# A change to a kernel

A Trainium2 kernel in raw Bass. Each change is traced through the code before it is run; then its result is given, and at the end why.

## The inputs

From the reference program:

~~~python
D_MODEL = 1024
BATCH = 1
SEQ = 1024
DEPTH = 1
CHUNK = 64
HEAD_DIM = 64
A_HEADS = 8
A_KV_HEADS = 2
A_GROUP = A_HEADS // A_KV_HEADS
WINDOW = 128
WINDOW_CHUNKS = WINDOW // CHUNK
BAND = WINDOW_CHUNKS * CHUNK
B_HEADS = 4
B_V_DIM = 2 * HEAD_DIM
Q_BLOCK = 128
A_Q = A_HEADS * HEAD_DIM
A_KV = A_KV_HEADS * HEAD_DIM
B_QK = B_HEADS * 2 * HEAD_DIM
B_V = B_HEADS * B_V_DIM
D_MIX = A_Q + B_V
D_IN = A_Q + 2 * A_KV + 2 * B_QK + B_V
SPLITS = [A_Q, A_Q + A_KV, A_Q + 2 * A_KV, A_Q + 2 * A_KV + B_QK, A_Q + 2 * A_KV + 2 * B_QK]
N_BUCKETS = 32
MAX_DISTANCE = 128
D_FF = 2816
CONV_WIDTH = 3
D_PLE = 256
NEG_INF = -1e30
EPS = 1e-6
kernel_name = 'hybrid_swa_sink_diffattn_convffn_block'
_drawn_inputs = setup_inputs
def setup_inputs(seed: int = 0) -> dict:
    key = jax.random.key(seed)
    ks = jax.random.split(key, 20)
    f32 = jnp.float32
    nrm = lambda k, shp, sc: jax.random.normal(k, shp, f32) * sc
    return {
        'x': nrm(ks[0], (BATCH, SEQ, D_MODEL), 1.0),
        'p': nrm(ks[1], (DEPTH, BATCH, SEQ, D_PLE), 1.0),
        'w_in': nrm(ks[2], (DEPTH, D_MODEL, D_IN), D_MODEL ** -0.5),
        'w_out': nrm(ks[3], (DEPTH, D_MIX, D_MODEL), D_MIX ** -0.5),
        'sinks': nrm(ks[4], (DEPTH, A_HEADS), 0.5),
        'lambda_q': nrm(ks[5], (DEPTH, 2, HEAD_DIM), 0.1),
        'lambda_k': nrm(ks[6], (DEPTH, 2, HEAD_DIM), 0.1),
        'subln_gain': 1.0 + nrm(ks[7], (DEPTH, B_V_DIM), 0.02),
        'rel_bias': nrm(ks[8], (N_BUCKETS, A_HEADS + B_HEADS), 0.5),
        'norm_mix': 1.0 + nrm(ks[9], (DEPTH, D_MODEL), 0.02),
        'norm_ffn': 1.0 + nrm(ks[10], (DEPTH, D_MODEL), 0.02),
        'norm_ple': 1.0 + nrm(ks[11], (DEPTH, D_MODEL), 0.02),
        'w_ffn_in': nrm(ks[12], (DEPTH, D_MODEL, 2 * D_FF), D_MODEL ** -0.5),
        'conv_w': nrm(ks[13], (DEPTH, CONV_WIDTH, D_FF), CONV_WIDTH ** -0.5),
        'conv_b': nrm(ks[14], (DEPTH, D_FF), 0.01),
        'w_ffn_out': nrm(ks[15], (DEPTH, D_FF, D_MODEL), D_FF ** -0.5),
        'w_ple': nrm(ks[16], (DEPTH, D_PLE, D_MODEL), D_PLE ** -0.5),
        'w_ple_gate': nrm(ks[17], (DEPTH, D_MODEL, D_MODEL), D_MODEL ** -0.5),
        'norm_final': 1.0 + nrm(ks[18], (D_MODEL,), 0.02),
    }
def setup_inputs(seed=0):
    import zlib
    import numpy as np
    out = dict(_drawn_inputs(seed))
    spreads = {}
    factors = {'sinks': 64.0,
     'subln_gain': 5.159,
     'norm_mix': 2.819,
     'norm_ffn': 4.352,
     'norm_ple': 64.0,
     'conv_b': 25.338,
     'norm_final': 8.444}
    for name, (base, spread) in spreads.items():
        noise = np.random.default_rng([zlib.crc32(name.encode()), seed]).standard_normal(out[name].shape)
        drawn = base * np.exp(spread * noise) if base else spread * noise
        out[name] = __import__('jax').numpy.asarray(drawn.astype(out[name].dtype))
    for name, factor in factors.items():
        out[name] = (out[name] * factor).astype(out[name].dtype)
    return out
~~~

## The kernel

This version passes the check below. Parts that the changes do not touch are left out, as marked.

~~~python
import math
from contextlib import ExitStack
import numpy as np
import concourse.bass as bass
from concourse import mybir
F32 = mybir.dt.float32
F32R = mybir.dt.float32r
ALU = mybir.AluOpType
ACT = mybir.ActivationFunctionType
AX = mybir.AxisListType
P = 128
D = 1024
SEQ = 1024
KD = D // P
NT = SEQ // P
CHUNK = 64
NCH = SEQ // CHUNK
HD = 64
# ... lines 19 to 26 left out
Q_SCALE = HD ** -0.5
QA0, KA0, VA0 = 0, 512, 640
QB0, KB0, VB0 = 768, 1280, 1792
HALF = 512
# ... lines 31 to 48 left out
def build(nc, x, p, w_in, w_out, sinks, lambda_q, lambda_k, subln_gain, rel_bias, norm_mix, norm_ffn,
          norm_ple, w_ffn_in, conv_w, conv_b, w_ffn_out, w_ple, w_ple_gate, norm_final, onehot,
          out, bias_rows, mix_a, mix_b):
    ctx = ExitStack()
    early = ExitStack()
    attn = ExitStack()
    late = ExitStack()
    def sb(stack, name, shape, dt=F32):
        return stack.enter_context(nc.sbuf_tensor(name, shape, dt))
# ... lines 58 to 61 left out
    first = ExitStack()
    act_t = sb(first, "act_t", [P, 2, KD, SEQ], F32R)
    first.close()
    act_f = sb(ctx, "act_f", [P, 2 * KD * SEQ])
# ... lines 66 to 68 left out
    ps = ctx.enter_context(nc.psum_tensor("ps", [P, 8, HALF], F32))
    psf = ps[:, :, :].rearrange("p b n -> p (b n)")
    k_a = sb(attn, "k_a", [P, 2, SEQ], F32R)
    v_a = sb(attn, "v_a", [P, 2 * NT, 2, P], F32R)
    w_raw = sb(attn, "w_raw", [P, KD, P])
    wq = sb(attn, "wq", [P, 12 * D], F32R)
    w_sl = wq[:, 0:4 * D].rearrange("p (s l k n) -> p s l k n", s=2, l=2, k=KD)
    qk = wq[:, 4 * D:12 * D].rearrange("p (s u l n) -> p s u l n", s=2, u=2, l=2)
# ... lines 77 to 79 left out
    lamt = sb(attn, "lamt", [P, 8])
    farc = sb(attn, "farc", [P, BH])
    x_in = sb(early, "x_in", [P, 2, D])
    xs0 = sb(early, "xs0", [P, 2, D])
    g_mix = sb(early, "g_mix", [P, D])
    wv_raw = sb(early, "wv_raw", [P, 2, KD, P])
    prow = sb(early, "prow", [P, P])
    oneh = sb(early, "oneh", [NB, NREL])
    relb = sb(early, "relb", [NB, AH + BH])
    brow = sb(early, "brow", [AH + BH, NREL])
# ... lines 90 to 95 stand in the diff
    bias_a = sb(attn, "bias_a", [P, 2, 2, P])
    g_sub = sb(attn, "g_sub", [P, P])
    o_sb = sb(attn, "o_sb", [P, 2, P])
# ... lines 99 to 112 stand in the diff
    xs = sb(late, "xs", [P, 2, D])
    g_ffn = sb(late, "g_ffn", [P, D])
    a_buf = sb(late, "a_buf", [P, D + 8])
    conv = sb(late, "conv", [P, D])
    gel = sb(late, "gel", [P, D])
    more = sb(late, "more", [P, 2 * D + HALF], F32R)
    late.close()
    other = ExitStack()
    raw_f = sb(other, "raw_f", [P, 3 * D])
    hx = sb(other, "hx", [P, NT, D], F32R)
# ... lines 123 to 125 left out
    other.close()
    def bits(ap):
        return ap.bitcast(F32)
    def wo(k, part):
        if k < 2:
            return act_t[:, part, 2 + k, :]
        at = {4: (0, 1), 5: (2, 3), 6: (4, 5), 2: (11, 12), 3: (13, 14), 7: (10, 15)}[k][part] * D
        return wbuf[:, at:at + D]
    HALF_X = slice(0, HALF), slice(HALF, SEQ)
# ... lines 135 to 143 left out
    def w_half(f, gate, half):
        return w_tile(f, gate)[:, HALF_X[half]]
# ... lines 146 to 173 left out
    x_blk = [[act_f[:, l * KD * SEQ + k * SEQ + HALF * hf:l * KD * SEQ + k * SEQ + HALF * (hf + 1)]
# ... lines 175 to 188 left out
    def wg_raw(r):
        return act_f[:, (KD + r) * SEQ:(KD + r + 1) * SEQ]
# ... lines 191 to 208 left out
    names = """a_stored ident_ready cols_in cols_t onehot_in brow_t brow_ready brow_out bias_in consts_in
    consts_ready consts_scaled gain_in sq0 ms0 pow0 xs0_ready tr0 xhi0 xlo0 wv_hi wv_lo vproj vhi vlo vshift
    w_loaded w_hi w_lo unit_done unit_hi unit_lo
    a_scores a_logits a_exp a_probs a_turned a_thi a_tlo a_pv a_ohi a_olo
# ... lines 213 to 219 left out
    S = type("S", (), sems)
    def ring(name, n):
        return [ctx.enter_context(nc.semaphore(f"{name}{k}")) for k in range(n)]
    x_loaded, wv_loaded, p_loaded = ring("x_loaded", 4), ring("wv_loaded", NF // 2), ring("p_loaded", 2)
    raw_loaded = ring("raw_loaded", 3)
    b_stored = ring("b_stored", 2)
    x_again = ring("x_again", NT)
    tiles = [[(KA0, P)]]
    for s in range(2):
        for u in range(2):
            tiles.append([(QA0 + HD * (2 * s + u), HD), (QA0 + HD * (4 + 2 * s + u), HD)])
    for hh in range(BH):
        tiles.append([(QB0 + P * hh, P)])
# ... lines 233 to 246 stand in the diff
        ms = (n - 5, n - 4) if n % NT == 1 else (n - 4,)
        return tuple(m for m in ms if 0 <= m < NBS)
    def y_bank(n, m):
        at = 5 * HALF + P * ((n - 1) % NT + 1 if n <= NBS else 0) + P * (m - turned_with(n)[0])
        return psf[:, at:at + P]
    C_ROWS = 2
    C_FROM = 22
    VIA_DRAM = 2 * NT
    def c_units(n):
        if n < C_FROM:
# ... lines 257 to 261 left out
    def c_bank(c):
        return c % 2 if c > NBS - C_FROM else 0
    O_ROWS = (4, 5, 6, 2, 3, 7)
    WO_ORDER = (0, 1) + O_ROWS
    WO_SPLITS = {20: (0,), 21: (1,), 25: (2,), 26: (3,), NBS: (4,), NBS + 2: (5,), NBS + 3: (6,)}
    def mix_dst(m, part):
        hh, i = m // NT, m % NT
        if m < VIA_DRAM:
            return mst[:, m % 2, part, 0:P]
        return act_t[:, part, 4 + hh, i * P:(i + 1) * P]
# ... lines 272 to 285 stand in the diff
        return src.rearrange("p (c q) -> p c q", q=CHUNK) if 1 <= u // 2 <= 4 else src
    def unit_scale(j):
        if j == 0 or (j > 4 and j % 2 == 0):
            return None
        return Q_SCALE if j <= 4 else -Q_SCALE
    def far_view(w):
        return psf[:, HALF:5 * HALF].rearrange("p (m x) -> p m x", m=2)[:, :, 0:w]
    def unit_bank(u):
        return u % 2 if u < FIRST_UNITS else 0
    w_in_v = w_in.rearrange("(k p) n -> p k n", p=P)
# ... lines 296 to 300 left out
    def _(sp):
# ... lines 302 to 317 left out
        for j in range(2):
            sp.dma_start(lqk[:, j], row(lambda_q[j], HD)).then_inc(S.consts_in, 16)
            sp.dma_start(lqk[:, 2 + j], row(lambda_k[j], HD)).then_inc(S.consts_in, 16)
# ... lines 321 to 323 left out
        def load_w(j):
            if j == 0:
                sp.wait_ge(S.wv_lo, 3)
            else:
                sp.wait_ge(S.w_lo, j)
            at = 0
            for c, n in tiles[j]:
                sp.dma_start(w_raw[:, :, at:at + n], w_in_v[:, :, c:c + n]).then_inc(S.w_loaded, 16)
                at += n
        for t in range(2, NT):
            sp.wait_ge(S.xs0_ready, t - 1)
            sp.dma_start(x_in[:, t % 2, :], x[t * P:(t + 1) * P, :]).then_inc(x_loaded[t % 2], 16)
            if t == 2:
                load_w(0)
        sp.wait_ge(S.brow_ready, 1)
        sp.dma_start(bias_rows, bass.AP(brow[:, :].tensor, brow[:, :].offset,
                                        [list(brow[:, :].ap[0]), [0, P], [1, NREL]])).then_inc(S.brow_out, 16)
        load_w(1)
        load_w(2)
# ... lines 343 to 351 left out
                         ).then_inc(S.bias_in, 16)
        for s in range(2):
            for g in range(2):
                for hh in range(2):
                    sp.dma_start(bias_a[HD * hh:HD * hh + HD, s, g, :],
                                 bass.AP(bias_rows.tensor, (4 * g + 2 * s + hh) * pitch + REL0 - HD,
                                         [[NREL - 1, HD], [1, P]])).then_inc(S.bias_in, 16)
        sp.dma_start(g_sub[:, :], row(subln_gain, P)).then_inc(S.bias_in, 16)
        sp.wait_ge(S.vlo, NT)
# ... lines 361 to 375 stand in the diff
                for e in range(2):
                    at = P * (2 * g + e)
                    sp.dma_start(bits(act_t[HD * e:HD * e + HD, l, kt, :]).rearrange("d (t q) -> d t q", q=P),
                                 mix_a[st * NT:(st + 1) * NT, :, l, at:at + P].rearrange("t d q -> d t q")
                                 ).then_inc(done, 16)
        def mix_b_back(hh, done):
            for l in range(2):
                sp.dma_start(bits(act_t[:, l, 4 + hh, :]).rearrange("d (i q) -> d i q", q=P),
                             mix_b[hh * NT:(hh + 1) * NT, :, l, :].rearrange("i d q -> d i q")).then_inc(done, 16)
        def residual(t):
            sp.dma_start(h[:, t, :], x[t * P:(t + 1) * P, :]).then_inc(x_again[t], 16)
        def load_wo(j):
            k = WO_ORDER[j]
            if j >= 3:
                sp.wait_ge(S.wo_lo, j - 2)
            sp.dma_start(raw[:, j % 3, :], w_out[k * P:(k + 1) * P, :]).then_inc(raw_loaded[j % 3], 16)
        for n in range(VIA_DRAM):
            sp.wait_ge(S.b_ylo, n + 1)
            sp.dma_start(mix_b[n], bits(mst[:, n % 2])).then_inc(b_stored[n % 2], 16)
# ... lines 395 to 401 stand in the diff
        sp.wait_ge(S.unit_done, NUNIT)
        mix_a_back(0, S.mix_c)
        mix_a_back(1, S.mix_c)
        sp.wait_ge(S.w_lo, NTILE)
        residual(0)
        residual(1)
        sp.wait_ge(b_stored[0], 16 * (VIA_DRAM // 2))
        sp.wait_ge(b_stored[1], 16 * (VIA_DRAM // 2))
        mix_b_back(0, S.mix_45)
# ... lines 411 to 432 left out
        def store_u(f):
# ... lines 434 to 439 left out
            else:
                sp.wait_ge(S.u_st, 112 * q + 16)
                sp.dma_start(u_ops[1, q], u_buf(f)[:, 0:HALF]).then_inc(S.u_st, 16)
                sp.dma_start(u_ops[6, q], u_buf(f)[:, HALF:SEQ]).then_inc(S.u_st, 16)
# ... lines 444 to 471 left out
        def load_b(n, q):
# ... lines 473 to 475 left out
            half = n % 2 if n <= 2 else n - 3
            sp.dma_start(res[n][q], w_ffn_out[f * P:(f + 1) * P, HALF * (1 - half if n <= 2 else half):
                                              HALF * (2 - half if n <= 2 else half + 1)]).then_inc(wv_loaded[q], 16)
# ... lines 479 to 552 left out
    def _(pool):
# ... lines 554 to 568 left out
        for n in range(NBS):
            o, st = o_t[:, :], 16 + 3 * (n % 2)
# ... lines 571 to 575 left out
            link(nc.gpsimd.tensor_scalar(stat[:, st + 1:st + 2], stat[:, st:st + 1], 1.0 / P, EPS, ALU.mult, ALU.add))
            link(nc.gpsimd.tensor_tensor(stat[:, st + 2:st + 3], stat[:, st + 1:st + 2], stat[:, 63:64], ALU.pow))
            if n == 0:
                pool.wait_ge(S.consts_scaled, 1)
            link(nc.gpsimd.tensor_scalar(o, o, stat[:, st + 2:st + 3], None, ALU.mult))
# ... lines 581 to 620 left out
        def su(f):
# ... lines 622 to 624 left out
            if f % 2 == 0:
                if q >= 1:
                    pool.wait_ge(S.u_st, 112 * q)
                minus(su_buf(3), a0[:, 0:HALF], a0[:, HALF:SEQ], S.su)
# ... lines 629 to 631 left out
            plus(su_buf(1), a0[:, HALF:SEQ], a1[:, HALF:SEQ], S.su)
# ... lines 633 to 667 left out
    def _(act):
        def copy(dst, src, done, scale=1.0):
            nc.scalar.activation(dst, src, ACT.Copy, scale=scale).then_inc(done, 1)
        def square(src, junk, acc, done):
            nc.scalar.activation(junk, src, ACT.Square, accum_out=acc).then_inc(done, 1)
        def split_v(r):
            act.wait_ge(wv_loaded[r], 16)
            copy(wv[:, 0, :, P * r:P * r + P], raws[r], S.wv_hi)
        def split_w(j):
            act.wait_ge(S.w_loaded, w_count[j])
# ... lines 678 to 684 stand in the diff
                act.wait_ge(x_loaded[t % 2], 16 * (t // 2 + 1))
                if t == 1:
                    act.wait_ge(S.wv_lo, 4)
                if t >= 2:
                    act.wait_ge(S.tr0, t - 1)
                square(x_in[:, t % 2, :], xs0[:, t % 2, :], stat[:, 56 + t % 2:57 + t % 2], S.sq0)
            if t == 0:
                for r in range(4):
                    split_v(r)
                act.wait_ge(S.cols_t, 1)
                copy(cols[:, :], ps[:, 7, 0:4 * NF], S.act_self)
                act.wait_ge(S.brow_t, 1)
                copy(brow[:, :], ps[0:AH + BH, 6, 0:NREL], S.brow_ready)
# ... lines 698 to 701 left out
            if 1 <= t <= NT:
                act.wait_ge(S.tr0, t)
                b = 2 * ((t - 1) % 2)
                copy(act_t[:, 0, :, (t - 1) * P:t * P], ps[:, b:b + 2, :].rearrange("p b (k n) -> p (b k) n", k=4),
                     S.xhi0)
            if t >= 2:
                u = t - 2
                act.wait_ge(S.vproj, u + 1)
                nc.scalar.activation(v_b[:, u, 0:3, 0:P], ps[:, 4 + u % 2, 0:V_CUT].rearrange("p (h n) -> p h n", h=3),
                                     ACT.Copy)
# ... lines 712 to 718 stand in the diff
        act.wait_ge(S.consts_ready, 1)
# ... lines 720 to 730 stand in the diff
            pr, w = n % 2, P * (n % NT + 1)
            o = 32 + 16 * pr
# ... lines 733 to 738 stand in the diff
                nc.scalar.activation(e_t[:, pr, m, 0:w], psf[:, at:at + w], ACT.Exp, scale=-1.0,
                                     bias=small[:, o + 2 + m:o + 3 + m],
                                     accum_out=small[:, o + 8 + m:o + 9 + m]).then_inc(S.b_exp, 1)
        def wo_hi(x):
            act.wait_ge(raw_loaded[x % 3], 16 * (x // 3 + 1))
            if x == 0:
                act.wait_ge(S.unit_done, NUNIT)
            if x == 2:
                act.wait_ge(S.b_scores, 2 * (NBS - NT))
            if x == 4:
                act.wait_ge(S.b_scores, 2 * NBS)
            if x == 5:
                act.wait_ge(S.b_pv, NBS)
            copy(wo(WO_ORDER[x], 0), raw[:, x % 3, :], S.wo_hi)
        def fill_hi(part):
# ... lines 754 to 771 stand in the diff
                    k0 = first_key(n, j % 2)
                    ex = e_a(n)[:, P * j + k0:P * (j + 1)]
                    nc.scalar.activation(ex, ex, ACT.Exp, bias=small[:, o + 4 + j:o + 5 + j],
                                         accum_out=small[:, o + 12 + j:o + 13 + j])
                nc.scalar.activation(small[:, o + 16:o + 20], small[:, o + 8:o + 12], ACT.Exp).then_inc(S.a_exp, 1)
            fill_hi(a_fill(n))
            if NA <= n < NA + 2:
                b_exps(n - NA)
        def pending_w(n):
            part = b_fill(n - 1) if n >= 1 else None
            if part is not None and part % 2 == 1:
                after_unit(FIRST_UNITS + part // 2)
        for n in range(NBS + 5):
            if 2 <= n <= NBS + 1:
                act.wait_ge(S.b_turned, n - 1)
            for m in turned_with(n - 1):
                act.wait_ge(S.b_yturned, turned_with(n - 1)[-1] + 1)
                if 2 <= m < VIA_DRAM:
                    act.wait_ge(b_stored[m % 2], 16 * (m // 2))
                if m == VIA_DRAM:
                    act.wait_ge(S.unit_done, NUNIT)
                copy(mix_dst(m, 0), y_bank(n - 1, m), S.b_yhi)
            if 2 <= n <= NBS + 1:
                m = n - 2
                w = P * (m % NT + 1)
# ... lines 797 to 804 stand in the diff
                act.wait_ge(S.b_pv, m + 1)
                if m >= 1:
                    act.wait_ge(S.b_sq, m)
                act.wait_ge(S.b_diff, m + 1)
                col = 4 * (m % 4)
                nc.scalar.activation(o_sb[:, :, :], ps[:, 7, 0:2 * P].rearrange("p (a q) -> p a q", a=2), ACT.Copy,
                                     scale=small[:, col:col + 1]).then_inc(S.b_part, 1)
            pending_w(n)
            if 2 <= n < NBS:
                b_exps(n)
            part = b_fill(n)
            if part is not None and part % 2 == 1:
                unit_hi(FIRST_UNITS + part // 2)
# ... lines 818 to 823 left out
        def op_hi(k):
# ... lines 825 to 866 left out
            copy(op(k)[:, 0, :], src, S.op_hi)
        def x_hi(g, j):
# ... lines 869 to 871 left out
            if g <= 2:
                t = j + 4 * (g - 1)
                copy(act_t[:, 0, :, t * P:(t + 1) * P], src.rearrange("p b (k n) -> p (b k) n", k=4), S.xhi1)
            elif g == 3:
                act.wait_ge(x_again[j], 32)
                act.wait_ge(x_again[j + 4], 32)
                copy(hx[:, :, 0:HALF].rearrange("p (u j) n -> p u j n", u=2)[:, :, j, :], src, S.xhi1)
            else:
                copy(t4x[:, j, 0:HALF], ps[:, b, :], S.xhi1)
# ... lines 881 to 903 left out
        def p1_out(f):
# ... lines 905 to 908 left out
            copy(p1_buf, ps[:, bank_of[1], :], S.p1_out)
        def tap0(f):
            act.wait_ge(S.c12, f + 1)
            nc.scalar.activation(conv[:, :], a_buf[:, 0:SEQ], ACT.Identity, scale=cols[:, f:f + 1],
# ... lines 913 to 956 left out
        def wg_split(r):
# ... lines 958 to 960 left out
            copy(act_t[:, 0, r, :], wg_raw(r), S.wg_hi)
        def wp_split(k):
            act.wait_ge(S.wp_in, 16 * KP)
            act.wait_ge(S.prod, NPROD + NSTEP)
            copy(wp[:, 0, k, :], wp_raw(k), S.wg_hi)
# ... lines 966 to 970 left out
        def ple_hi(t):
# ... lines 972 to 976 left out
            copy(pt[:, t % 2, 0, :], ps[:, 5 if t < 2 else 2, 0:DPLE], S.xhi2)
# ... lines 978 to 1010 left out
    def _(dve):
# ... lines 1012 to 1016 left out
        def low(dst, src, hi, done, scale=None):
            if scale is None:
                ins = nc.vector.tensor_tensor(dst, src, hi.bitcast(F32), ALU.subtract)
            else:
                ins = nc.vector.scalar_tensor_tensor(out=dst, in0=src, scalar=scale, in1=hi.bitcast(F32),
                                                     op0=ALU.mult, op1=ALU.subtract)
            if done is not None:
                ins.then_inc(done, 1)
            return ins
        def mean_eps(src, dst, width, done):
            nc.vector.tensor_scalar(dst, src, 1.0 / width, EPS, ALU.mult, ALU.add).then_inc(done, 1)
        def split_v(r):
            dve.wait_ge(S.wv_hi, r + 1)
            dst = wv[:, :, :, P * r:P * r + P]
            low(dst[:, 1], raws[r], dst[:, 0], S.wv_lo)
        def split_w(j):
            dve.wait_ge(S.w_hi, j + 1)
            low(w_sl[:, j % 2, 1], w_raw[:, :, :], w_sl[:, j % 2, 0], S.w_lo)
        for t in range(NT + 2):
# ... lines 1036 to 1053 left out
            if 1 <= t <= NT:
                dve.wait_ge(S.xhi0, t)
                b = 2 * ((t - 1) % 2)
                sl = slice((t - 1) * P, t * P)
                low(act_t[:, 1, :, sl], ps[:, b:b + 2, :].rearrange("p b (k n) -> p (b k) n", k=4),
                    act_t[:, 0, :, sl], S.xlo0)
            if t >= 2:
                u = t - 2
                dve.wait_ge(S.vhi, u + 1)
                low(v_b[:, u, 0:3, P:2 * P], ps[:, 4 + u % 2, 0:V_CUT].rearrange("p (h n) -> p h n", h=3),
                    v_b[:, u, 0:3, 0:P], None)
                low(v_b[:, u, 3, P:2 * P], ps[:, 6 + u % 2, 0:P], v_b[:, u, 3, 0:P], None)
                low(v_a[:, u, 1, :], ps[:, 6 + u % 2, P:2 * P], v_a[:, u, 0, :], S.vlo)
        dve.wait_ge(S.consts_in, 16 * 6)
        for j in range(2):
            nc.vector.tensor_tensor(lqk[:, j], lqk[:, j], lqk[:, 2 + j], ALU.mult).then_inc(S.dve_self, 1)
        self_n[0] += 2
        dve.wait_ge(S.dve_self, self_n[0])
        for j in range(2):
            nc.vector.reduce_sum(lamt[:, j:j + 1], lqk[:, j], AX.X)
        for e in range(2):
            rows = slice(HD * e, HD * e + HD)
            link(nc.vector.tensor_copy(
                sinkt[rows, 0:4].rearrange("p (s g) -> p s g", s=2),
# ... lines 1078 to 1095 stand in the diff
        link(nc.vector.tensor_tensor(lamt[:, 4:5], lamt[:, 3:4], lamt[:, 2:3], ALU.subtract))
        link(nc.vector.tensor_scalar(lamt[:, 5:6], lamt[:, 4:5], -LAMBDA_INIT, None, ALU.add))
        dve.wait_ge(S.bias_in, 16 * (BH + 8 + 1))
        link(nc.vector.tensor_scalar(g_sub[:, :], g_sub[:, :], 1.0 - LAMBDA_INIT, None, ALU.mult))
        for hb in range(BH):
            ins = nc.vector.tensor_scalar(bias_b[:, hb, :], bias_b[:, hb, :], farc[:, hb:hb + 1], -1.0,
                                          ALU.subtract, ALU.mult)
        link(ins)
        nc.vector.memset(bias_b[0:HD, :, P + HD:2 * P], MASKED).then_inc(S.consts_scaled, 1)
        dve.wait_ge(S.consts_scaled, 1)
# ... lines 1106 to 1120 left out
        def b_logits(n):
# ... lines 1122 to 1125 left out
            for m in range(2):
                at = HALF * (1 + 2 * m)
                dve.wait_ge(S.b_scores, 2 * n + m + 1)
                if w > nw:
                    link(nc.vector.tensor_reduce(small[:, o + m:o + m + 1], psf[:, at:at + w - nw], axis=AX.X, op=ALU.min))
                near = psf[:, at + w - nw:at + w]
# ... lines 1132 to 1134 left out
                    accum_out=small[:, o + 2 + m:o + 3 + m]).then_inc(S.b_max, 1)
        def wo_low(x):
            dve.wait_ge(S.wo_hi, x + 1)
            low(wo(WO_ORDER[x], 1), raw[:, x % 3, :], wo(WO_ORDER[x], 0), S.wo_lo)
        def c_add(c):
            sl = slice(HALF * (c % 2), HALF * (c % 2 + 1))
            dve.wait_ge(x_again[c // 2], 16)
            dve.wait_ge(S.c_done, c + 1)
            nc.vector.tensor_tensor(h[:, c // 2, sl], ps[:, c_bank(c), :], h[:, c // 2, sl], ALU.add).then_inc(S.c_added, 1)
        def fill_lo(part):
# ... lines 1145 to 1153 stand in the diff
                    dve.wait_ge(S.a_turned, n - 2)
                for j in range(4):
                    g, c = j // 2, j % 2
                    k0 = first_key(n, c)
                    ins = nc.vector.tensor_tensor_reduce(
                        out=e_a(n)[:, P * j + k0:P * (j + 1)],
                        in0=ps[:, 1 + 2 * (n % 2) + g, P * c + k0:P * (c + 1)],
                        in1=bias_a[:, s, g, k0:P], scale=1.0, scalar=LOWEST, op0=ALU.add, op1=ALU.max,
                        accum_out=small[:, o + j:o + j + 1])
                    if k0:
                        nc.vector.memset(e_a(n)[:, P * j:P * j + k0], 0.0)
                link(ins)
                sink = [sinkt[:, 4 * x + 2 * s:4 * x + 2 * s + 2].unsqueeze(2).to_broadcast([P, 2, 2]) for x in range(2)]
                mx, neg, dif = (small[:, o + 4 * x:o + 4 * x + 4].rearrange("p (g c) -> p g c", g=2) for x in range(3))
# ... lines 1168 to 1181 stand in the diff
                dve.wait_ge(S.a_exp, m + 1)
                link(nc.vector.tensor_tensor(small[:, o + 20:o + 24], small[:, o + 12:o + 16], small[:, o + 16:o + 20],
                                             ALU.add))
                link(nc.vector.reciprocal(small[:, o + 24:o + 28], small[:, o + 20:o + 24]))
                ex = e_a(m).rearrange("p (j k) -> p j k", j=4)
                nc.vector.tensor_tensor(ex, ex, small[:, o + 24:o + 28].unsqueeze(2).to_broadcast([P, 4, P]),
                                        ALU.mult).then_inc(S.a_probs, 1)
            fill_lo(a_fill(n))
            if n == NA:
                b_logits(0)
            if n == NA + 1:
                b_diffs(0)
                b_logits(1)
        def pending_w(n):
            part = b_fill(n - 1) if n >= 1 else None
            if part is not None and part % 2 == 1:
                after_unit(FIRST_UNITS + part // 2)
        for n in range(NBS + 5):
            if 2 <= n <= NBS:
                b_diffs(n - 1)
            if 2 <= n <= NBS + 1:
# ... lines 1203 to 1205 left out
                low(a_t[:, 1, 0:w], psf[:, 5 * HALF:5 * HALF + w], a_t[:, 0, 0:w], S.b_tlo)
            for m in turned_with(n - 1):
                dve.wait_ge(S.b_yhi, turned_with(n - 1)[-1] + 1)
                low(mix_dst(m, 1), y_bank(n - 1, m), mix_dst(m, 0), S.b_ylo)
# ... lines 1210 to 1212 left out
            part = b_fill(n)
            if part is not None and part % 2 == 1:
                unit_lo(FIRST_UNITS + part // 2)
# ... lines 1216 to 1231 left out
        def op_lo(k):
# ... lines 1233 to 1246 left out
            low(op(k)[:, 1, :], src, op(k)[:, 0, :], S.op_lo)
        def x_lo(g, j):
# ... lines 1249 to 1251 left out
            if g <= 2:
                sl = slice((j + 4 * (g - 1)) * P, (j + 4 * (g - 1) + 1) * P)
                low(act_t[:, 1, :, sl], src.rearrange("p b (k n) -> p (b k) n", k=4), act_t[:, 0, :, sl], S.xlo1)
            elif g == 3:
                dst = hx[:, :, :].rearrange("p (u j) n -> p u j n", u=2)[:, :, j, :]
                low(dst[:, :, HALF:D], src, dst[:, :, 0:HALF], S.xlo1)
            else:
                low(t4x[:, j, HALF:D], ps[:, b, :], t4x[:, j, 0:HALF], S.xlo1)
# ... lines 1260 to 1311 left out
        def u4_c22(f):
# ... lines 1313 to 1319 left out
            nc.vector.tensor_tensor(u_buf(f)[:, HALF:SEQ], ps[:, bank_of[5], :], u3_buf, ALU.add).then_inc(S.c22, 1)
# ... lines 1321 to 1330 left out
        def c12(f):
# ... lines 1332 to 1335 left out
            nc.vector.tensor_tensor(a_buf[:, 2 + HALF:2 + SEQ], ps[:, bank_of[3], :], u2_buf, ALU.add).then_inc(S.c12, 1)
        def taps(f):
# ... lines 1338 to 1340 left out
            link(nc.vector.scalar_tensor_tensor(out=conv[:, :], in0=a_buf[:, 1:1 + SEQ], scalar=tap(1), in1=conv[:, :],
                                                op0=ALU.mult, op1=ALU.add))
            nc.vector.scalar_tensor_tensor(out=conv[:, :], in0=a_buf[:, 2:2 + SEQ], scalar=tap(2), in1=conv[:, :],
# ... lines 1344 to 1417 left out
        def ple_lo(t):
            dve.wait_ge(S.xhi2, t + 1)
            b = 3 if t < 2 else 0
            low(ut[:, t % 2, 1, :], ps[:, b:b + 2, :].rearrange("p b n -> p (b n)"), ut[:, t % 2, 0, :], None)
            low(pt[:, t % 2, 1, :], ps[:, 5 if t < 2 else 2, 0:DPLE], pt[:, t % 2, 0, :], S.xlo2)
        for s in range(NSTEP):
# ... lines 1424 to 1436 left out
            if r == 5 and 1 <= q <= KD:
                dve.wait_ge(S.wg_hi, q)
                low(act_t[:, 1, q - 1, :], wg_raw(q - 1), act_t[:, 0, q - 1, :], S.wg_lo)
# ... lines 1440 to 1448 left out
        for k in range(KP):
            dve.wait_ge(S.wg_hi, KD + k + 1)
            low(wp[:, 1, k, :], wp_raw(k), wp[:, 0, k, :], S.wg_lo)
# ... lines 1452 to 1474 left out
    def _(pe):
        def mm(dst, lhs, rhs, start, stop):
            return nc.tensor.matmul(dst, lhs, rhs, start=start, stop=stop)
# ... lines 1478 to 1481 left out
        mm(ps[0:AH + BH, 6, 0:NREL], relb[:, :], oneh[:, :], True, True).then_inc(S.brow_t, 1)
# ... lines 1483 to 1487 left out
        for t in range(NT + 1):
# ... lines 1489 to 1493 left out
            if t >= 1:
# ... lines 1495 to 1498 left out
                    pe.wait_ge(S.brow_ready, 1)
                    pe.wait_ge(S.act_self, 1)
                if u >= 2:
                    pe.wait_ge(S.vlo, u - 1)
                for k in range(KD):
                    for n, (a, b) in enumerate(SPLIT3):
                        st, en = k == 0 and n == 0, k == KD - 1 and n == 2
                        lhs = act_t[:, a, k, u * P:(u + 1) * P]
                        mm(ps[:, 4 + u % 2, 0:V_CUT], lhs, wv[:, b, k, 0:V_CUT], st, en)
# ... lines 1508 to 1514 stand in the diff
                    pe.wait_ge(S.xlo0, NT)
                if u < FIRST_UNITS:
                    if u >= 2:
                        pe.wait_ge(S.unit_lo, u - 1)
                else:
                    pe.wait_ge(S.unit_lo, u)
            for k in range(KD) if part is None else range(KD // 2 * part, KD // 2 * (part + 1)):
                for n, (a, b) in enumerate(SPLIT3):
                    ins = mm(ps[:, unit_bank(u), :], w_sl[:, j % 2, a, k, :],
                             act_t[:, b, k, HALF * half:HALF * (half + 1)],
                             k == 0 and n == 0, k == KD - 1 and n == 2)
            if part != 0:
                ins.then_inc(S.unit_done, 1)
        def c_unit(c):
            t, half = c // 2, c % 2
            if c == 0:
                pe.wait_ge(S.wo_lo, C_ROWS)
                pe.wait_ge(S.mix_c, 16 * 4 * C_ROWS)
                pe.wait_ge(S.unit_lo, NUNIT)
            elif c == NBS - C_FROM + 1:
                pe.wait_ge(S.b_exp, 2 * NBS)
            else:
                pe.wait_ge(S.c_added, c - 1 if c_bank(c - 1) != c_bank(c) else c)
            for k in range(C_ROWS):
                for n, (a, b) in enumerate(SPLIT3):
# ... lines 1540 to 1551 stand in the diff
            if n == 0:
                pe.wait_ge(S.a_logits, NA)
            if i == 0:
                pe.wait_ge(S.unit_lo, 14 + 4 * hb)
            if n >= 1:
                pe.wait_ge(S.b_exp, 2 * n)
            for kc in range(0, w, HALF):
                ke = min(w, kc + HALF)
                for z, (a, b) in enumerate(SPLIT3):
                    for m in range(2):
                        rows = slice(HD * m, HD * m + HD)
                        at = HALF * (1 + 2 * m)
                        ins = mm(psf[:, at + kc:at + ke], qk[rows, hb % 2, 0, a, i * P:(i + 1) * P],
                                 qk[rows, hb % 2, 1, b, kc:ke], z == 0, z == 2)
                        if ke == w and z == 2:
# ... lines 1567 to 1576 stand in the diff
                    k0 = first_key(n, c)
                    for m, (a, b) in enumerate(SPLIT3):
# ... lines 1579 to 1604 stand in the diff
                pe.wait_ge(S.a_probs, m + 1)
                if m >= 1:
                    pe.wait_ge(S.a_tlo, m)
                for j in range(4):
                    ins = nc.tensor.transpose(ps[:, 5, P * j:P * (j + 1)], e_a(m)[:, P * j:P * (j + 1)],
                                              ident[:, :])
                ins.then_inc(S.a_turned, 1)
            if NA <= n < NA + 2:
                b_score(n - NA)
            if a_fill(n) is not None:
                unit(FIRST_UNITS + a_fill(n) // 2, a_fill(n) % 2)
        for n in range(NBS + 4):
            if 2 <= n < NBS:
                b_score(n)
            if b_fill(n) is not None:
                unit(FIRST_UNITS + b_fill(n) // 2, b_fill(n) % 2)
# ... lines 1621 to 1637 left out
            if 2 <= n <= NBS + 1:
                m = n - 2
                hb, nk = m // NT, m % NT + 1
                if m == 0:
                    pe.wait_ge(S.a_olo, NA)
# ... lines 1643 to 1645 left out
                for k in range(nk):
                    mm(ps[:, 7, 0:2 * P], a_t[:, 0, k * P:(k + 1) * P], v_b[:, k, hb, :], k == 0, False)
                    ins = mm(ps[:, 7, 0:P], a_t[:, 1, k * P:(k + 1) * P], v_b[:, k, hb, 0:P], False, k == nk - 1)
# ... lines 1649 to 1652 left out
        def oproj(i, rows):
            t = O_TILE[i]
            for k in rows:
# ... lines 1656 to 1659 left out
                for n, (a, b) in enumerate(SPLIT3):
                    for half in range(2):
                        ins = mm(ps[:, 2 * (i % 2) + half, :], act_t[:, a, k, t * P:(t + 1) * P],
                                 wo(k, b)[:, HALF * half:HALF * (half + 1)],
                                 k == O_ROWS[0] and n == 0, k == O_ROWS[-1] and n == 2)
            if rows[-1] == O_ROWS[-1]:
# ... lines 1666 to 1712 left out
        x_b22 = [[act_t[:, b, 4 + k, HALF:SEQ] for k in range(4)] for b in range(2)]
        x_t1 = [[act_t[:, b, k, HALF:SEQ] for k in range(4)] for b in range(2)]
# ... lines 1715 to 1717 left out
        def product(n, f, x):
# ... lines 1719 to 1723 left out
            for k in range(4):
                for z, (a, b) in enumerate(SPLIT3):
                    ins = mm(dst, op(i)[:, a, k * P:(k + 1) * P], x[b][k], k == 0 and z == 0,
# ... lines 1727 to 1784 left out
        def step(r, q):
# ... lines 1786 to 1797 left out
            for j in range(4):
                for z, (a, b) in enumerate(SPLIT3):
                    ins = mm(ps[:, banks(r)[j], :], u[:, a, j * P:(j + 1) * P], w[:, b, :],
# ... lines 1801 to 1819 left out
        for t in range(NT):
# ... lines 1821 to 1825 left out
            for k in range(KD):
                if t == 0:
                    pe.wait_ge(S.wg_lo, k + 1)
                for n, (a, b) in enumerate(SPLIT3):
                    for half in range(2):
                        ins = mm(ps[:, 3 + half, :], ut[:, t % 2, a, k * P:(k + 1) * P],
                                 act_t[:, b, k, HALF * half:HALF * (half + 1)],
# ... lines 1833 to 1842 left out
            for k in range(KP):
                for n, (a, b) in enumerate(SPLIT3):
                    for half in range(2):
                        ins = mm(ps[:, 5 + half, :], pt[:, t % 2, a, k * P:(k + 1) * P],
                                 wp[:, b, k, HALF * half:HALF * (half + 1)],
                                 k == 0 and n == 0, k == KP - 1 and n == 2)
            ins.then_inc(S.pp_done, 1)
    ctx.close()
_INS = ['x', 'p', 'w_in', 'w_out', 'sinks', 'lambda_q', 'lambda_k', 'subln_gain', 'rel_bias', 'norm_mix',
        'norm_ffn', 'norm_ple', 'w_ffn_in', 'conv_w', 'conv_b', 'w_ffn_out', 'w_ple', 'w_ple_gate', 'norm_final']
def kernel(**inputs):
# ... lines 1854 to 1868 left out
    args.append(nc.dram_tensor("out_0", (SEQ, D), F32, kind="ExternalOutput").ap())
    args.append(nc.dram_tensor("bias_rows", (AH + BH, P, NREL), F32).ap())
    args.append(nc.dram_tensor("mix_a", (2 * NT, HD, 2, HALF), F32).ap())
# ... lines 1872 to 1874 left out
    return r.results[0]["out_0"].reshape(1, SEQ, D)
~~~

## The check

Each version is built for the chip and then run in the instruction-level simulator with its race detector on. The run must end, and the outputs must be finite and agree with the reference within bounds. A version can fail by a data race, a semaphore race, a deadlock, NaN or inf, wrong values, a read of memory that it has not written, or a refusal by the build. The simulator fills memory that was never written with NaN and refuses most reads of bytes that still belong to an earlier tile. The race detector takes semaphore waits and drains, with what follows from them, as order. Queue order serves between TensorE's matmuls and transposes, except in the row-tile case below; on another engine it does not order a compute instruction's write after an earlier compute instruction's read, whatever the distance. It also counts as data races, when nothing orders them, two engines on one PSUM bank and 32-partition quadrant, reads included; two matmuls from different row tiles of one tiling mode into one bank and quadrant; and two Pool instructions in which different Q7 cores both read or both write the same 16 partitions, the cores being counted from each operand's start partition. A wait on an engine's compute instruction covers its earlier compute instructions. Most reads of SBUF or PSUM bytes last written under another tensor's name are refused, padding included.

## Change 1, to the kernel above

~~~diff
--- before.py
+++ after.py
@@ -90,6 +90,9 @@
     lqk = sb(early, "lqk", [P, 4, HD])
     sink_row = sb(early, "sink_row", [P, AH])
     early.close()
+    by_type = ExitStack()
+    e_r = sb(by_type, "e_r", [P, 2, 2, SEQ], F32R)
+    by_type.close()
     e_t = sb(attn, "e_t", [P, 2, 2, SEQ])
     a_t = sb(attn, "a_t", [P, 2, SEQ], F32R)
     bias_b = sb(attn, "bias_b", [P, BH, 2 * P])
@@ -99,14 +102,15 @@
     o_t = sb(attn, "o_t", [P, P])
     mst = sb(attn, "mst", [P, 2, 2, P], F32R)
     attn.close()
-    mst_a = a_t[:, :, HALF:2 * HALF]
+    mst_a = e_r[:, :, :, 2 * P:HALF]
     y_t = [bias_a[:, 0, 0, :], bias_a[:, 0, 1, :]]
     sq_out = bias_a[:, 1, 0, :]
     wv = wq[:, 2 * D:12 * D].rearrange("p (l k n) -> p l k n", l=2, k=KD)
     V_CUT = 3 * P
     raws = [wv_raw[:, 0], wv_raw[:, 1], w_raw[:, :, :],
             xs0[:, 1, :].rearrange("p (k n) -> p k n", k=KD), wv_raw[:, 0]]
-    q_a = wq[:, 4 * D:12 * D].rearrange("p (s l c u q) -> p s l c u q", s=2, l=2, c=NCH, u=2)
+    q_a = wq[:, 4 * D:12 * D].rearrange("p (h s l c u q) -> p h s l c u q", h=2, s=2, l=2, c=NCH // 2,
+                                          u=2)
     raw = sb(late, "raw", [P, 3, D])
     h = sb(late, "h", [P, NT, D])
     wbuf = sb(late, "wbuf", [P, 16 * D], F32R)
@@ -233,14 +237,21 @@
         tiles.append([(KB0 + P * hh, P)])
     NTILE = len(tiles)
     NUNIT = 2 * NTILE
-    FIRST_UNITS = 7
+    FIRST_UNITS = 8
+    UNITS = [0, 1, 2, 3, 4, 5, 6, 8, 7, 9] + list(range(10, NUNIT))
     w_count = np.cumsum([16 * len(t) for t in tiles]).tolist()
     NA, NBS = 2 * NT, BH * NT
     HALVES = 2 * (NUNIT - FIRST_UNITS)
+    def a_cols(n):
+        return slice(HALF * (n % 2), HALF * (n % 2 + 1))
+    def a_src(n):
+        return ps[0:HD, 6:8, 2 * P * (n % 2):2 * P * (n % 2 + 1)]
     def a_fill(n):
-        return n if n < NA + 2 else None
+        if n < 4:
+            return n
+        return n - 2 if 6 <= n < NA + 2 else None
     def b_fill(n):
-        return NA + 2 + n if n < HALVES - NA - 2 else None
+        return NA + n if n < HALVES - NA else None
     def turned_with(n):
         if n % NT == 0:
             return ()
@@ -272,14 +283,14 @@
     def e_a(n):
         return e_t[:, n % 3 // 2, n % 3 % 2, HALF:2 * HALF]
     def first_key(n, c):
-        return HD if n % NT == 0 and c == 0 else 0
+        return HD if n // 2 == 0 and c == 0 else 0
     def tile_dst(j, half, part):
         sl = slice(HALF * half, HALF * (half + 1))
         if j == 0:
             return k_a[:, part, sl]
         st, u = (j - 1) // 2, (j - 1) % 2
         if st < 2:
-            return q_a[:, st, part, NCH // 2 * half:NCH // 2 * (half + 1), u, :]
+            return q_a[:, half, st, part, :, u, :]
         return qk[:, st % 2, u, part, sl]
     def unit_src(u):
         src = ps[:, unit_bank(u), :]
@@ -361,15 +372,14 @@
         sp.wait_ge(S.vhi, NT)
         sp.dma_start(bits(v_a[HD:P, NT:2 * NT]), bits(v_a[0:HD, 0:NT])).then_inc(S.vshift, 16)
         sp.dma_start(bits(v_a[0:HD, NT + 1:2 * NT]), bits(v_a[HD:P, 0:NT - 1])).then_inc(S.vshift, 16)
-        for j in range(3, 6):
+        for j in range(3, 7):
             load_w(j)
         for n in range(NA):
             sp.wait_ge(S.a_olo, n + 1)
-            sp.dma_start(mix_a[n], bits(mst_a[0:HD])).then_inc(S.a_stored, 16)
+            sp.dma_start(mix_a[n % 2 * NT + n // 2].rearrange("d l (g x) -> d l g x", g=2), bits(mst_a[0:HD])
+                         ).then_inc(S.a_stored, 16)
             if n % 4 == 0:
-                load_w(6 + n // 4)
-            if n == NA - 1:
-                load_w(10)
+                load_w(7 + n // 4)
         def mix_a_back(kt, done):
             g, st = kt // 2, kt % 2
             for l in range(2):
@@ -395,7 +405,7 @@
             if n in (0, 4):
                 load_w(11 + n // 4)
             if n == 10:
-                sp.wait_ge(S.a_pv, NA)
+                sp.wait_ge(S.a_pv, NT)
                 sp.wait_ge(S.a_stored, 16 * NA)
                 for j in range(3):
                     load_wo(j)
@@ -678,7 +688,7 @@
             if j == 1:
                 act.wait_ge(S.vproj, NT)
             if j >= 2:
-                act.wait_ge(S.unit_done, 2 * (j - 1))
+                act.wait_ge(S.unit_done, 9 if j == 5 else 2 * (j - 1))
             copy(w_sl[:, j % 2, 0], w_raw[:, :, :], S.w_hi)
         for t in range(NT + 2):
             if t < NT:
@@ -712,7 +722,7 @@
                 nc.scalar.activation(v_b[:, u, 3, 0:P], ps[:, 6 + u % 2, 0:P], ACT.Copy)
                 copy(v_a[:, u, 0, :], ps[:, 6 + u % 2, P:2 * P], S.vhi)
         def unit_hi(u):
-            j, half = u // 2, u % 2
+            j, half = UNITS[u] // 2, UNITS[u] % 2
             act.wait_ge(S.unit_done, u + 1)
             copy(tile_dst(j, half, 0), unit_src(u), S.unit_hi, unit_scale(j) or 1.0)
         split_w(1)
@@ -720,11 +730,11 @@
         nc.scalar.activation(lamt[:, 2:4], lamt[:, 0:2], ACT.Exp).then_inc(S.act_self, 1)
         for u in range(FIRST_UNITS):
             unit_hi(u)
-            if u % 2 == 1:
+            if u in (1, 3, 5):
                 split_w((u + 3) // 2)
         next_w = [5]
         def after_unit(u):
-            if u % 2 == 1 and next_w[0] < NTILE:
+            if (u == FIRST_UNITS or u % 2 == 1) and next_w[0] < NTILE:
                 split_w(next_w[0])
                 next_w[0] += 1
         def b_exps(n):
@@ -733,6 +743,8 @@
             if n >= 2:
                 act.wait_ge(S.b_diff, n - 1)
                 act.wait_ge(S.b_turned, n - 1)
+            if n == 2:
+                act.wait_ge(S.a_stored, 16 * NA)
             for m in range(2):
                 at = HALF * (1 + 2 * m)
                 act.wait_ge(S.b_max, 2 * n + m + 1)
@@ -754,18 +766,20 @@
             if part is not None and part % 2 == 1:
                 unit_hi(FIRST_UNITS + part // 2)
                 after_unit(FIRST_UNITS + part // 2)
-        for n in range(NA + 3):
+        for n in range(NA + 4):
             o = 32 * (n % 2)
-            if n >= 3:
-                m = n - 3
-                act.wait_ge(S.a_pv, m + 1)
+            if n >= 4:
+                m = n - 4
+                act.wait_ge(S.a_pv, m // 2 + 1)
                 if m >= 1:
                     act.wait_ge(S.a_stored, 16 * m)
-                copy(mst_a[0:HD, 0, :], ps[0:HD, 6 + m % 2, :], S.a_ohi)
+                copy(mst_a[0:HD, 0], a_src(m), S.a_ohi)
             if 2 <= n <= NA + 1:
                 m = n - 2
                 act.wait_ge(S.a_turned, m + 1)
-                copy(a_t[:, 0, 0:HALF], ps[:, 5, :], S.a_thi)
+                if m >= 2:
+                    act.wait_ge(S.a_pv, m // 2)
+                copy(a_t[:, 0, a_cols(m)], ps[:, 5, :], S.a_thi)
             if n < NA:
                 act.wait_ge(S.a_logits, n + 1)
                 for j in range(4):
@@ -797,8 +811,8 @@
                 act.wait_ge(S.b_turned, m + 1)
                 if m >= 1:
                     act.wait_ge(S.b_pv, m)
-                if m == 4:
-                    act.wait_ge(S.a_stored, 16 * NA)
+                if m == 0:
+                    act.wait_ge(S.a_pv, NT)
                 copy(a_t[:, 0, 0:w], psf[:, 5 * HALF:5 * HALF + w], S.b_thi)
             if 3 <= n <= NBS + 2:
                 m = n - 3
@@ -1078,18 +1092,18 @@
                 sink_row[rows, :].rearrange("p (g s e) -> p s g e", g=2, s=2)[:, :, :, e]))
         nc.vector.tensor_scalar(sinkt[:, 4:8], sinkt[:, 0:4], -1.0, None, ALU.mult).then_inc(S.consts_ready, 1)
         def unit_lo(u):
-            j, half = u // 2, u % 2
+            j, half = UNITS[u] // 2, UNITS[u] % 2
             dve.wait_ge(S.unit_hi, u + 1)
             low(tile_dst(j, half, 1), unit_src(u), tile_dst(j, half, 0), S.unit_lo,
                 unit_scale(j))
         split_w(1)
         for u in range(FIRST_UNITS):
             unit_lo(u)
-            if u % 2 == 1:
+            if u in (1, 3, 5):
                 split_w((u + 3) // 2)
         next_w = [5]
         def after_unit(u):
-            if u % 2 == 1 and next_w[0] < NTILE:
+            if (u == FIRST_UNITS or u % 2 == 1) and next_w[0] < NTILE:
                 split_w(next_w[0])
                 next_w[0] += 1
         dve.wait_ge(S.act_self, 2)
@@ -1145,9 +1159,9 @@
             if part is not None and part % 2 == 1:
                 unit_lo(FIRST_UNITS + part // 2)
                 after_unit(FIRST_UNITS + part // 2)
-        for n in range(NA + 3):
+        for n in range(NA + 4):
             if n < NA:
-                s = n // NT
+                s = n % 2
                 o = 32 * (n % 2)
                 dve.wait_ge(S.a_scores, n + 1)
                 if n >= 3:
@@ -1168,14 +1182,14 @@
                 link(nc.vector.scalar_tensor_tensor(out=neg, in0=mx, scalar=-1.0, in1=sink[1], op0=ALU.mult,
                                                     op1=ALU.min))
                 nc.vector.tensor_tensor(dif, neg, sink[0], ALU.add).then_inc(S.a_logits, 1)
-            if n >= 3:
-                m = n - 3
+            if n >= 4:
+                m = n - 4
                 dve.wait_ge(S.a_ohi, m + 1)
-                low(mst_a[0:HD, 1, :], ps[0:HD, 6 + m % 2, :], mst_a[0:HD, 0, :], S.a_olo)
+                low(mst_a[0:HD, 1], a_src(m), mst_a[0:HD, 0], S.a_olo)
             if 2 <= n <= NA + 1:
                 m = n - 2
                 dve.wait_ge(S.a_thi, m + 1)
-                low(a_t[:, 1, 0:HALF], ps[:, 5, :], a_t[:, 0, 0:HALF], S.a_tlo)
+                low(a_t[:, 1, a_cols(m)], ps[:, 5, :], a_t[:, 0, a_cols(m)], S.a_tlo)
             if 1 <= n <= NA:
                 m = n - 1
                 o = 32 * (m % 2)
@@ -1508,7 +1522,7 @@
                         ins = mm(ps[:, 6 + u % 2, 0:2 * P], lhs, wv[:, b, k, V_CUT:], st, en)
                 ins.then_inc(S.vproj, 1)
         def unit(u, part=None):
-            j, half = u // 2, u % 2
+            j, half = UNITS[u] // 2, UNITS[u] % 2
             if part != 1:
                 pe.wait_ge(S.w_lo, j + 1)
                 if u == 0:
@@ -1540,12 +1554,12 @@
                     ins = mm(ps[:, c_bank(c), :], act_t[:, a, k, t * P:(t + 1) * P],
                              wo(k, b)[:, HALF * half:HALF * (half + 1)], k == 0 and n == 0, k == C_ROWS - 1 and n == 2)
             ins.then_inc(S.c_done, 1)
-        def a_out(m, g, c):
-            return ps[0:HD, 6 + m % 2, 2 * P * g:2 * P * (g + 1)].rearrange("d (e c q) -> d e c q", e=2, c=2)[:, :, c, :]
+        def a_out(g, c):
+            return ps[0:HD, 6 + g, :].rearrange("d (s e c q) -> d s e c q", s=2, e=2, c=2)[:, :, :, c, :]
         for u in range(FIRST_UNITS):
             unit(u)
         pe.wait_ge(S.vlo, NT)
-        pe.wait_ge(S.unit_lo, 6)
+        pe.wait_ge(S.unit_lo, 8)
         def b_score(n):
             hb, i = n // NT, n % NT
             w = P * (i + 1)
@@ -1567,10 +1581,10 @@
                             ins.then_inc(S.b_scores, 1)
         for n in range(NA + 3):
             if n < NA:
-                s, t = n // NT, n % NT
+                s, t = n % 2, n // 2
                 if n >= 2:
                     pe.wait_ge(S.a_logits, n - 1)
-                if t == 0 and s == 1:
+                if t == NT // 2 and s == 0:
                     pe.wait_ge(S.unit_lo, 10)
                 for c in range(2):
                     ch = 2 * t + c
@@ -1579,26 +1593,27 @@
                         for g in range(2):
                             rows = slice(HD * g, HD * g + HD)
                             ins = mm(ps[:, 1 + 2 * (n % 2) + g, P * c + k0:P * (c + 1)],
-                                     q_a[rows, s, a, ch, :, :].rearrange("p u q -> p (u q)"),
+                                     q_a[rows, ch // 8, s, a, ch % 8, :, :].rearrange("p u q -> p (u q)"),
                                      k_a[rows, b, (ch - 1) * CHUNK + k0:(ch + 1) * CHUNK], m == 0, m == 2)
                 ins.then_inc(S.a_scores, 1)
-            if n >= 3:
-                m = n - 3
-                pe.wait_ge(S.a_tlo, m + 1)
-                if m >= 2:
-                    pe.wait_ge(S.a_olo, m - 1)
-                if m == 0:
+            if n >= 4 and n % 2 == 0:
+                t = n // 2 - 2
+                pe.wait_ge(S.a_tlo, 2 * t + 2)
+                if t >= 1:
+                    pe.wait_ge(S.a_olo, 2 * t)
+                if t == 0:
                     pe.wait_ge(S.vshift, 32)
                 for g in range(2):
                     for c in range(2):
                         at = P * (2 * g + c)
-                        if first_key(m, c):
+                        if first_key(2 * t, c):
                             kr, vt = slice(HD, P), NT
                         else:
-                            kr, vt = slice(0, P), (m % NT if c else NT + m % NT)
+                            kr, vt = slice(0, P), (t if c else NT + t)
                         for z, (a, b) in enumerate(SPLIT3):
-                            ins = mm(a_out(m, g, c), v_a[kr, vt, a, HD * g:HD * g + HD],
-                                     a_t[kr, b, at:at + P], z == 0, z == 2)
+                            rhs = a_t[kr, b, :].rearrange("k (s x) -> k s x", s=2)[:, :, at:at + P]
+                            ins = mm(a_out(g, c), v_a[kr, vt, a, HD * g:HD * g + HD],
+                                     rhs.rearrange("k s (e q) -> k s e q", e=2), z == 0, z == 2)
                 ins.then_inc(S.a_pv, 1)
             if 2 <= n <= NA + 1:
                 m = n - 2
~~~

### Trace

1. Diff in order.
- `e_r`: F32R alias at the address of `e_t`; `mst_a` moves from `a_t[:, :, HALF:]` to `e_r[:, :, :, 256:512]`.
- `q_a`: half `h` becomes the outer index.
- `FIRST_UNITS` 7→8; `UNITS` swaps units 7 and 8; `a_cols`, `a_src`, `a_fill`, `b_fill`, `first_key`, `tile_dst` follow.
- SP: loads 3..6 early, then `load_w(7 + n // 4)`; the store index is reordered; `a_pv` counts to NT.
- ACT, DVE: A loop one trip longer; evacuation reads banks 6 and 7 together; `a_t` has two column slots; new waits in `b_exps(2)` and `b_thi`.
- PE: s=n%2, t=n//2; one PV per pair into bank 6+g.

2. Alias space. `by_type` opens just after `early.close()` and closes before `e_t` of equal size [P,2,2,1024], so addresses coincide. In A, `e_a(n)` uses columns 512:1024 of three of the four rows. `b_exps(0)` and `b_exps(1)` write 0:128 and 0:256. `mst_a` takes 256:512, so live bytes are disjoint. First overlap is `b_exps(2)`, w=384, behind `act.wait_ge(S.a_stored, 16 * NA)`; later exps follow that wait on ACT. Each exp rewrites 0:w under `e_t` before the transposes read it, and the stores read what was written as `e_r`. No foreign-name read appears.

3. Is the store legal? Source `bits(mst_a[0:HD])` is [64,2,2,256] with steps 2048, 1024, 1. The l and g dims merge into one of step 1024, count 4. The DRAM side is [64,2,2,256] and contiguous. Shapes agree, and each run is 1 KiB.

4. Index agreement. Store n goes to `n % 2 * NT + n // 2` = s*NT+t, which `mix_a_back` reads as `st * NT:(st + 1) * NT`. PV output column in bank 6+g is s*256+e*128+c*64+q; `a_src(n)` takes both banks at 256*(n%2), giving (g, e c q). `mix_a_back` takes P*(2g+e). These match. The rhs is `a_t` split (s x) with 128 columns at P*(2g+c), then (e q): [k,2,2,64], equal to the output's dims, 256 columns. Each c group finishes (z==2) before the next start flag clears the bank's bits, so the sum survives, as the Trainium skill's PSUM page requires for groups sharing a bank.

5. Unit order. Positions 0..7 are units 0..6 and 8: tiles 0,1,2 whole, half 0 of tiles 3 and 4. Scores t=0..3 need half 0 for both s: wait `unit_lo, 8`. At n=8 `t == NT // 2 and s == 0` waits 10, covering units 7 and 9. `unit_src` tests u//2 in 1..4, positions 2..9, which are exactly tiles 1..4 after the swap. The bank for position 7 is 1; scores in bank 1 come after `unit_lo` 8.

6. Weight slots. Tile 5 overwrites slot 1 of tile 3, whose last use is position 8, so `unit_done` 9 is right. Tile 6 overwrites tile 4, last used at position 9: 10 is right. Tile 4 splits after u=5, needing 6. `after_unit(8)` gives 5, 9 gives 6, 11 gives 7 (needs 12: tile 5's positions 10, 11). All consistent.

7. Does a q region get overwritten early? Tile 5 writes `qk[:, 0]`, bytes 4D..8D of `wq`, now q half 0. Its unit 10 has parts 4,5 at n=6,7. PE at n=7 issues score 7 before part 1, whose increment is `unit_done` 11; `unit_hi(10)` waits it, and a wait on a compute instruction covers its engine's earlier compute instructions. So t≤3 is finished. Tile 7 writes 8D..12D: unit 14, parts 12,13 at n=14,15, after score 15. The two empty fills at n=4,5 create exactly this.

8. PSUM conflict: ACT `a_src(m+1)` and DVE `a_src(m)` now share banks 6 and 7, where two engines' reads collide by the PSUM page. ACT for m+1 waits `a_stored` 16*(m+1); SP issues store m after `a_olo` m+1, hence after DVE's read. DVE for m+1 waits `a_ohi` m+2. PE for pair t waits `a_olo` 2t, both evacuations of pair t-1. Each pairing is ordered. The same chain serializes the stores, so `a_stored` never has two DMAs in flight.

9. `a_t` reuse. ACT writing m≥2 waits `a_pv` m//2, the PV of pair m//2-1, which read that slot. DVE follows through `a_thi`. PE waits `a_tlo` 2t+2. B's first write at m=0 waits `a_pv` NT=8; PE increments at n=4,6,...,18, eight times. `wo` loads also wait 8. The old m==4 wait was for `mst_a` inside `a_t`, no longer there.

10. Deadlock, PE trip n=10: score waits `a_logits` 9 (DVE trip 8). PV t=3 waits `a_tlo` 8 and `a_olo` 6. DVE trip 9 gives `a_tlo` 8 from `a_thi` 8, ACT trip 9, which wants `a_turned` 8 (PE trip 9) and `a_pv` 3 (PE trip 8). `a_olo` 6 needs `a_ohi` 6, ACT trip 9, m=5, `a_pv` 3 and `a_stored` 80. No wait points forward. At n=4, `a_tlo` 2 comes from DVE trip 3. At n=18, `a_tlo` 16 comes from DVE trip 17.

11. SP interlock. `load_w(6)` waits `w_lo` 6, DVE trip 1. Store 0 precedes `load_w(7)`, `w_lo` 7 at trip 3. Store 4 precedes `load_w(8)`, `w_lo` 8 at trip 9 (unit 11, parts at n=8,9); ACT trip 9 wants only store 4, trip 10 wants store 5. Store 8, then `load_w(9)`: `w_lo` 9 at trip 13, and ACT trip 13 wants store 8. Store 12, then `load_w(10)`: `w_lo` 10 at trip 17, and ACT trip 17 wants store 12. It is tight and never circular. `b_fill` gives part 16 at n=0, unit 16, as the former 18 with base 7 did; the B schedule is unchanged.

12. Edges. `first_key` now marks n=0,1, both s of t=0; DVE zeroes their e columns, and PV uses rows 64..127 with `vt` NT, whose rows come from the shift DMA (`vshift` 32). `bias_a[:, s]` and the sinks use s=n%2. DVE `low` has one PSUM input and one SBUF input on partitions 0:64, legal. Early buffers under `e_r` were read in the first phase; the waits through `vproj`, `unit_lo` and `a_pv` separate them.

13. Weighing. No fault was found. The riskiest new access is ACT's read of banks 6 and 7 beside DVE's, closed by `act.wait_ge(S.a_stored, 16 * m)`. Next is the q overwrite, closed by `unit_done` 11 and 15. Left-out lines with an old `a_pv` count would be a residual risk. The forecast is a pass.

Verdict before the run: it passes the check (chance of passing: 88 in 100).

### Result

The version passed the check. It also gave the right result on a Trainium2 chip.

## Why change 1 passed

A near version failed with a data race:

~~~text
RaceCondition: Single-core race (core 0)
WRITE(wq) without proper synchronization with prior op READ(wq) which is PE instruction #955, but this WRITE is only synchronized with PE instructions through #950.
Prior Instruction I-8042 :  PE Matmult out=[dt.float32@ps_set+512:[[4096, 128], [1, 128]]] in=[dt.float32r@k_a_set+576:[[2048, 64], [1, 128]], dt.float32r@wq_set+7424:[[12288, 64], [1, 128]]] start_tensor_calc=False stop_tensor_calc=True tile_size=(64, 128) tile_position=(0, 0) 
[cut]
~~~

From that version to this one:

~~~diff
--- before.py
+++ after.py
@@ -110,5 +110,6 @@
     raws = [wv_raw[:, 0], wv_raw[:, 1], w_raw[:, :, :],
             xs0[:, 1, :].rearrange("p (k n) -> p k n", k=KD), wv_raw[:, 0]]
-    q_a = wq[:, 4 * D:12 * D].rearrange("p (s l c u q) -> p s l c u q", s=2, l=2, c=NCH, u=2)
+    q_a = wq[:, 4 * D:12 * D].rearrange("p (h s l c u q) -> p h s l c u q", h=2, s=2, l=2, c=NCH // 2,
+                                          u=2)
     raw = sb(late, "raw", [P, 3, D])
     h = sb(late, "h", [P, NT, D])
@@ -247,7 +248,9 @@
         return ps[0:HD, 6:8, 2 * P * (n % 2):2 * P * (n % 2 + 1)]
     def a_fill(n):
-        return n if n < NA + 2 else None
+        if n < 4:
+            return n
+        return n - 2 if 6 <= n < NA + 2 else None
     def b_fill(n):
-        return NA + 2 + n if n < HALVES - NA - 2 else None
+        return NA + n if n < HALVES - NA else None
     def turned_with(n):
         if n % NT == 0:
@@ -288,5 +291,5 @@
         st, u = (j - 1) // 2, (j - 1) % 2
         if st < 2:
-            return q_a[:, st, part, NCH // 2 * half:NCH // 2 * (half + 1), u, :]
+            return q_a[:, half, st, part, :, u, :]
         return qk[:, st % 2, u, part, sl]
     def unit_src(u):
@@ -1591,5 +1594,5 @@
                             rows = slice(HD * g, HD * g + HD)
                             ins = mm(ps[:, 1 + 2 * (n % 2) + g, P * c + k0:P * (c + 1)],
-                                     q_a[rows, s, a, ch, :, :].rearrange("p u q -> p (u q)"),
+                                     q_a[rows, ch // 8, s, a, ch % 8, :, :].rearrange("p u q -> p (u q)"),
                                      k_a[rows, b, (ch - 1) * CHUNK + k0:(ch + 1) * CHUNK], m == 0, m == 2)
                 ins.then_inc(S.a_scores, 1)
~~~

The order most easily broken was the queries' reuse as B-tile space. `qk[:, 0]` lies on 4D..8D of `wq`.

In the near version that range held s=0 for all 16 chunks. The reported read, `wq_set+7424`, is 4096+2048+1280: s=0, low part, chunk 10. `k_a_set+576` is 9*64, so it belongs to score 10 (t=5, c=0, g=0, m=2), its fifth matmul. Number 950 therefore ends trip 9. There the near `a_fill` gave part 9, the end of unit 12, whose `unit_done` releases the copies. Unit 12 is tile 6, half 0; its low part fills 4096+3072 to 4096+3583, which contains 7424. The writer is cut; `unit_lo(12)` on DVE is likely. A completed unit orders only the matmuls before it, not score 10.

Now `q_a[rows, ch // 8, s, a, ch % 8, :, :]` puts only t=0..3 in 4D..8D, read by scores 0..7. `return n - 2 if 6 <= n < NA + 2 else None` ends unit 10 at n=7, after score 7. Unit 14, first into 8D..12D, ends at n=15, after score 15. The layout is the edit that removes the fault: unit 10 writes only s=0, chunks 0 to 3, which scores 0 and 2 read, so with `return n` it would end at n=5 and still follow its readers; by the same count units 11 to 17 follow theirs, and the empty fills only add margin (not run). The rule, that a wait on an engine's compute instruction covers its earlier compute instructions, comes from the stated check; the message shows its limit.

The trace in hindsight. The forecast was right. Step 7 decided it: half 0 is read through score 7, unit 10's parts fall at n=6,7, unit 14's at n=14,15, and "The two empty fills at n=4,5 create exactly this." Recounted, step 7 is false in its extents: tile 5 writes only 4D..6D and tile 7 only 8D..10D, counted in fp32 columns and not bytes, while tiles 6 and 8 write the rest. The order it found is sufficient, but the empty fills are not what closes the hazard. Step 13 ranked the bank 6 and 7 reads above the q overwrite; the near run failed at the latter. The pass settles, for the simulator, the SP interlock of step 11 and the alias of step 2; the chip result is reported separately. Step 12's remark on early buffers, and the residual doubt over left-out `a_pv` waits, rested on lines not printed.

To carry over. When a buffer is reused region by region while its readers are reordered, map the reader's indices and the writer's to offsets, and check that the unit whose completion releases each overwrite is issued on PE after the last score reading that region.
